# A change to a kernel

A Trainium2 kernel in Tile. Each change is traced through the code before it is run; then its result is given, and at the end why.

## The inputs

From the reference program:

~~~python
D_MODEL = 1024
BATCH = 1
SEQ = 1024
DEPTH = 1
D_MIX = D_MODEL
ATT_WIDTH = D_MIX // 2
SSD_WIDTH = D_MIX - ATT_WIDTH
HEAD_DIM = 64
N_Q_HEADS = ATT_WIDTH // HEAD_DIM
N_KV_HEADS = 2
Q_PER_KV = N_Q_HEADS // N_KV_HEADS
ROPE_AXIS_DIM = HEAD_DIM // 2
ROPE_THETA = 10000.0
Q_BLOCK = 128
GRID_W = 64
SSD_HEAD_DIM = 64
SSD_HEADS = SSD_WIDTH // SSD_HEAD_DIM
SSD_GROUPS = 2
HEADS_PER_GROUP = SSD_HEADS // SSD_GROUPS
D_STATE = 128
CONV_WIDTH = 5
CONV_CH = SSD_WIDTH + 2 * SSD_GROUPS * D_STATE
CHUNK = 128
N_DIRS = 2
D_FF = 2816
PLE_DIM = 256
N_NORMS = 4
ALPHA = (2.0 * DEPTH) ** 0.25
BETA = (8.0 * DEPTH) ** -0.25
SPLIT_SIZES = [N_Q_HEADS * HEAD_DIM, N_KV_HEADS * HEAD_DIM, N_KV_HEADS * HEAD_DIM,
               SSD_WIDTH, SSD_WIDTH, SSD_GROUPS * D_STATE, SSD_GROUPS * D_STATE,
               N_DIRS * SSD_HEADS]
IN_PROJ_WIDTH = sum(SPLIT_SIZES)
SPLIT_POINTS = [int(v) for v in np.cumsum(SPLIT_SIZES)[:-1]]
LN_EPS = 1e-5
RMS_EPS = 1e-6
~~~

The reference program's inputs, by name, type and shape:

~~~text
x: float32 [1, 1024, 1024]
p: float32 [1, 1, 1024, 256]
ln_g: float32 [1, 4, 1024]
ln_b: float32 [1, 4, 1024]
ffn1_w_in: float32 [1, 1024, 5632]
ffn1_w_out: float32 [1, 2816, 1024]
w_in: float32 [1, 1024, 2320]
q_norm: float32 [1, 64]
k_norm: float32 [1, 64]
conv_w: float32 [1, 5, 1024]
conv_b: float32 [1, 1024]
dt_bias: float32 [1, 2, 8]
a_log: float32 [1, 2, 8]
d_skip: float32 [1, 8]
ssd_norm: float32 [1, 512]
w_out: float32 [1, 1024, 1024]
ffn2_w_in: float32 [1, 1024, 5632]
ffn2_w_out: float32 [1, 2816, 1024]
ple_w: float32 [1, 256, 1024]
ple_gate_w: float32 [1, 1024, 1024]
ple_gate_b: float32 [1, 1024]
~~~

## The kernel

This version passes the check below. Parts that the changes do not touch are left out, as marked.

~~~python
import math
from contextlib import ExitStack, contextmanager
import numpy as np
import concourse.bass as bass
import concourse.tile as tile
from concourse import mybir
F32 = mybir.dt.float32
F32R = mybir.dt.float32r
BF16 = mybir.dt.bfloat16
AF = mybir.ActivationFunctionType
ALU = mybir.AluOpType
AX = mybir.AxisListType
PSUM = bass.MemoryType.PSUM
DRAM = bass.MemoryType.DRAM
P = 128
S = 1024
D = 1024
NT = S // P
KD = D // P
# ... lines 20 to 22 left out
HD = 64
NQ = 8
NKV = 2
SSDH = 8
ALPHA = 2.0 ** 0.25
# ... lines 28 to 30 left out
class Layer:
    def __init__(self, ctx, tc, I, out):
        self.ctx, self.tc, self.nc, self.I, self.out = ctx, tc, tc.nc, I, out
        self.const = ctx.enter_context(tc.tile_pool(name="const", bufs=1))
        self.big = ctx.enter_context(tc.tile_pool(name="big", bufs=2, space=PSUM))
        self.sm = ctx.enter_context(tc.tile_pool(name="sm", bufs=4, space=PSUM))
        self.dram = ctx.enter_context(tc.tile_pool(name="dram", bufs=1, space=DRAM))
        self.small = ctx.enter_context(tc.tile_pool(name="small", bufs=4))
        self.ring = ctx.enter_context(tc.tile_pool(name="ring", bufs=10))
        self.xp = ctx.enter_context(tc.tile_pool(name="xp", bufs=1))
        nc = self.nc
        self.ident = self.const.tile([P, P], F32, name="ident")
        self.mhalf = self.const.tile([P, 16], F32, name="mhalf")
        nc.gpsimd.memset(self.mhalf, -0.5)
        self.pend = []
    def psb(self):
        return self.big.tile([P, 1024], F32, name="big")
    def pss(self):
        return self.sm.tile([P, 512], F32, name="sm")
    @contextmanager
    def in_order(self, *engines):
        cur = self.nc.cur_bb
        traced = cur.bb.instructions
        last = traced[-1]
        yield
        assert self.nc.cur_bb is cur
        start = next(k for k in reversed(range(len(traced))) if traced[k] is last) + 1
        dep = mybir.DependencyInfo(mybir.DependencyClass.NoSync, mybir.DependencyReason.DATA)
        before = {}
        for i in traced[start:]:
            if i.engine in engines:
                if i.engine in before:
                    self.tc.add_manual_dep(i, before[i.engine].name, dep, reason="in_order")
                before[i.engine] = i
    def last(self, engine):
        traced = self.nc.cur_bb.bb.instructions
        return next(i for i in reversed(traced) if i.engine == engine)
    def behind(self, engine):
        return self.tc.issue_after(self.last(engine))
    def lo(self, out, full, hi, eng=None):
        (eng or self.nc.vector).tensor_tensor(out=out, in0=full, in1=hi.bitcast(F32), op=ALU.subtract)
    def open_raw(self, ctx, n):
        self.rp = ctx.enter_context(self.tc.tile_pool(name="rawp", bufs=n, side="right"))
    def raw(self, src, n=1024):
        r = self.rp.tile([P, 1024], F32, name="raw")
        self.nc.sync.dma_start(out=r[:, :n], in_=src)
# ... lines 77 to 82 stand in the diff
        return b
    def wload(self, src, pool=None):
        r = self.raw(src)
        return [self.split(r[:, i * 512:(i + 1) * 512], pool=pool) for i in range(2)]
    def mm3(self, ps, pairs):
        n = 3 * len(pairs)
        i = 0
        for (ah, al), (bh, bl) in pairs:
            for a, b in ((ah, bl), (al, bh), (ah, bh)):
                self.nc.tensor.matmul(ps, lhsT=a, rhs=b, start=(i == 0), stop=(i == n - 1))
                i += 1
    def newton(self, r, v, n):
        V = self.nc.vector
        t = self.small.tile([P, 16], F32, name="rs_t")[:, :n]
        V.tensor_tensor(out=t, in0=r, in1=r, op=ALU.mult)
        V.tensor_tensor(out=t, in0=t, in1=v, op=ALU.mult)
        V.tensor_scalar(out=t, in0=t, scalar1=-0.5, scalar2=1.5, op0=ALU.mult, op1=ALU.add)
        V.tensor_tensor(out=r, in0=r, in1=t, op=ALU.mult)
# ... lines 101 to 107 left out
    def tok(self, xT, t, ks=range(KD)):
        h, c = t // 4, slice((t % 4) * P, (t % 4 + 1) * P)
        return [tuple(x[:, k % 4, c] for x in xT[h][k // 4]) for k in ks]
# ... lines 111 to 116 left out
    def ln_stats(self, a, size=512):
        nc = self.nc
        n = D // size
# ... lines 120 to 139 stand in the diff
        nc.vector.tensor_scalar(out=v, in0=var, scalar1=scale, scalar2=LN_EPS / ALPHA ** 2, op0=ALU.mult, op1=ALU.add)
        nc.gpsimd.tensor_tensor(out=r, in0=v, in1=self.mhalf[:, :1], op=ALU.pow)
# ... lines 142 to 153 stand in the diff
        ms = [slice(i * (D // n), (i + 1) * (D // n)) for i in range(n)]
        def centre(m):
            V.scalar_tensor_tensor(out=a[:, m], in0=a[:, m], scalar=mv[:, 0:1], in1=gb[0][:, m], op0=ALU.subtract, op1=ALU.mult)
        centre(ms[0])
        V.scalar_tensor_tensor(out=t, in0=r, scalar=h, in1=r, op0=ALU.mult, op1=ALU.mult)
        V.scalar_tensor_tensor(out=s, in0=t, scalar=1.5, in1=r, op0=ALU.add, op1=ALU.mult)
# ... lines 160 to 163 left out
    def to_xT(self, a, xT, t, apart=False):
# ... lines 165 to 170 left out
        ps = [x.rearrange("p (k t) -> p k t", t=P) for x in ps]
# ... lines 172 to 174 left out
        for u in range(2):
            hi, lo = (x[:, :, c] for x in xT[t // 4][u])
            nc.scalar.copy(out=hi, in_=ps[u])
            self.lo(lo, ps[u], hi)
    def pop(self, n=1):
        for _ in range(n):
# ... lines 181 to 215 stand in the diff
    def right_sums(self, c, i, wo):
        nc, V = self.nc, self.nc.vector
        pool = c.enter_context(self.tc.tile_pool(name=f"wsum{i}", bufs=1))
        to = [self.dram.tile([4, P, 512], F32, name=f"wT{i}_{q}") for q in range(NP)]
        lo, hi = slice(0, 512), slice(512, 1024)
        made = []
        def store():
            for dst, src in made:
                nc.sync.dma_start(out=dst, in_=src)
            made.clear()
        def load(q):
            w1, w2 = (pool.tile([P, D], F32, name=n) for n in ("wr1", "wr2"))
            nc.sync.dma_start(out=w1, in_=wo[2 * q])
            nc.sync.dma_start(out=w2, in_=wo[2 * q + 1])
            return w1, w2, pool.tile([P, 512], F32, name="wt2")
        def sums(q, w1, w2, t):
# ... lines 232 to 237 left out
        tiles = {}
        def step(n):
            q = n // 2
            if n % 2:
                return sums(q, *tiles[q])
            with self.behind(mybir.EngineType.SP):
                store()
                if q < NP:
                    tiles[q] = load(q)
        return pool, to, [lambda n=n: step(n) for n in range(2 * NP + 1)]
    def left_factors(self, i, tmp):
        nc, V = self.nc, self.nc.vector
        hS = [self.dram.tile([7, P, 512], F32, name=f"hS{i}_{j}") for j in range(NP)]
        lo, hi = slice(0, 512), slice(512, 1024)
        even = []
        def store(f, h):
            def put(k, src):
                nc.sync.dma_start(out=hS[f // 2][k], in_=src)
            def combine(name, a, b, op=ALU.subtract):
                t = tmp.tile([P, 512], F32, name=name)
                V.tensor_tensor(out=t, in0=a, in1=b, op=op)
                return t
            if f % 2 == 0:
                put(0, h[:, lo])
                put(6, combine("h3", h[:, lo], h[:, hi]))
                even.append(h)
            else:
                e = even.pop()
                put(1, h[:, lo])
                put(3, h[:, hi])
                s1 = combine("h1", e[:, hi], h[:, hi], ALU.add)
                s2 = combine("h2", s1, e[:, lo])
                put(4, s1)
                put(2, s2)
                put(5, combine("h3", h[:, lo], s2))
        return hS, store
    def ffn_rest(self, X, tmp, to, blocks, p1, sg, between=(), G=None):
        between = list(between)
        nc = self.nc
        V, G, A = nc.vector, G or nc.gpsimd, nc.scalar
        b2, b1, b3, b22, b4 = blocks
        u2, u3, p5 = (tmp.tile([P, 512], F32, name=name) for name in ("u2", "u3", "p5"))
        V.tensor_tensor(out=u2, in0=p1, in1=self.product(b2, X["T2"]), op=ALU.add)
        if between:
            between.pop(0)()
        A.copy(out=p5, in_=self.product(b1, X["T1"]))
        if between:
            between.pop(0)()
        V.tensor_tensor(out=u3, in0=u2, in1=self.product(b3, X["T3"]), op=ALU.add)
        G.tensor_tensor(out=u2, in0=u2, in1=p5, op=ALU.add)
        G.tensor_tensor(out=p5, in0=u3, in1=p5, op=ALU.add)
        V.tensor_tensor(out=u3, in0=u3, in1=self.product(b22, X["T4"]), op=ALU.add)
        V.tensor_tensor(out=sg[:, 512:], in0=u2, in1=self.product(b4, X["B22"]), op=ALU.add)
        A.activation(out=sg, in_=sg, func=AF.Silu)
        V.tensor_tensor(out=sg[:, :512], in0=sg[:, :512], in1=u3, op=ALU.mult)
        V.tensor_tensor(out=sg[:, 512:], in0=sg[:, 512:], in1=p5, op=ALU.mult)
        to(sg)
    def ffn_h(self, X, wi, tmp, store, pre=(), done=0, aside=None, mark=None, raws=()):
        nc = self.nc
        def first(f):
            g, u = raws if f == done and raws else (self.raw(wi[f, 0]), self.raw(wi[f, 1]))
            p1, sg = pre[f] if f < len(pre) else self.ffn_first(X, tmp, tmp.tile([P, S], F32, name="sg"), g)
            return (g, u, tmp), p1, sg
# ... lines 301 to 315 left out
        self.slots = (self.slots + 1) % 8
        return self.xp.tile([P, 4, 512], F32R, name=names[self.slots])
    def ring_raw(self, src):
        r = self.ring.tile([P, 1024], F32, name="blk")
        self.nc.sync.dma_start(out=r, in_=src)
        return r
    def ffn_strassen(self, c, hS, wo, wT, acc, load, affine, hooks, last):
        nc = self.nc
        V, A = nc.vector, nc.scalar
        mp = c.enter_context(self.tc.tile_pool(name="macc", bufs=1))
        scale = 0.5 / ALPHA
        lo, hi = slice(0, 512), slice(512, 1024)
# ... lines 328 to 334 left out
            raws[n] = self.ring.tile([P, 2, 512], F32, name="blk")
            nc.sync.dma_start(out=raws[n][:, 0], in_=hS[j][k])
            nc.sync.dma_start(out=raws[n][:, 1], in_=right(j))
        def split(n):
            r = raws.pop(n)
            b = parts[n] = self.slot().rearrange("p (b l) c -> p b l c", l=2)
            A.copy(out=b[:, :, 0], in_=r)
            self.lo(b[:, :, 1], r, b[:, :, 0])
# ... lines 343 to 360 left out
        def behind(to):
            with self.behind(mybir.EngineType.SP):
                load(*C[to])
# ... lines 364 to 401 left out
    def ffn_y(self, c, i, x, hS, wo, wT, weights, after=None, xln=None):
# ... lines 403 to 406 left out
        acc = [pools[t // 4].tile([P, D], F32, name=f"acc{i}_{t}") for t in range(NT)]
# ... lines 408 to 418 left out
        self.slots = -1
# ... lines 420 to 450 left out
        def last(q):
            stats.append(self.ln_stats(acc[4 + q]))
            if q:
                norm(4 + q + q // 3)
# ... lines 455 to 461 left out
        nc, I = self.nc, self.I
        V, A = nc.vector, nc.scalar
        self.eD = self.dram.tile([NT, P, D], F32, name="eD")
        a = slice(0, 512)
        first = [pool.tile([P, 4, 512], F32, name=f"xET4{j}") for j in "hl"]
        first = [t[:, k] for t in first for k in range(4)]
# ... lines 468 to 470 left out
            r, b = first.pop(0), self.ring.tile([P, 2, 512], F32R, name="blk")
# ... lines 472 to 506 left out
        sg = [tmp.tile([P, S], F32, name="sg") for f in range(3)]
# ... lines 508 to 514 left out
        X = dict(B11=self.unit(0, 0), B21=self.unit(0, 1))
# ... lines 516 to 518 left out
        def put(name, k, src):
            return lambda: self.put(X, name, k, a, src)
# ... lines 521 to 524 left out
            def do():
                w[f, i] = self.split(sg[f][:, i * 512:(i + 1) * 512])
# ... lines 527 to 542 left out
        for i, ((t, n), work) in enumerate(zip(units, beside)):
# ... lines 544 to 546 left out
        work = []
        X["T1"], X["T3"], X["T4"] = self.unit(1, 0), rest("T3"), rest("T4")
        a11, a12, a21, a22 = (gu[:, i, j * 512:(j + 1) * 512] for i in range(2) for j in range(2))
        m = [tmp.tile([P, 512], F32, name=f"s{k + 1}") for k in range(4)]
        blocks0 = []
# ... lines 552 to 561 left out
            def do():
                X["B22"] = X["B22"] or self.unit(1, 1)
                self.put(X, "B22", k, a, r22[k])
            return do
        work += [b22(k) for k in range(4)]
        pre = []
        for f, n in enumerate((5, 6, 7)):
            p1 = tmp.tile([P, 512], F32, name="p1")
# ... lines 570 to 575 left out
        for do in work:
            do()
        return X, pre, blocks0
    def in_proj(self, c, xT):
        nc, tc, I = self.nc, self.tc, self.I
        vpool = c.enter_context(tc.tile_pool(name="qkv", bufs=1))
        V = vpool.tile([P, NT, NKV, 2, HD], F32R, name="V")
# ... lines 583 to 589 left out
        with ExitStack() as c2:
            self.xn_pool, wk = (c2.enter_context(tc.tile_pool(name=n, bufs=2)) for n in ("xturn", "xwork"))
# ... lines 592 to 605 left out
        ps = self.pss()
# ... lines 607 to 612 left out
    def q_weights(self):
        self.wq = [b for i in range(4) for b in self.wload(self.I["wq"][i])]
    def qq(self, t, xT):
        ps = self.pss()
# ... lines 617 to 622 left out
    def qkv_part(self, c, xT):
        nc, tc, I = self.nc, self.tc, self.I
        Q, K, V = self.qkv
        tabs = c.enter_context(tc.tile_pool(name="tabs", bufs=1))
        wk = c.enter_context(tc.tile_pool(name="qwork", bufs=2))
# ... lines 628 to 632 left out
        T = {}
# ... lines 634 to 636 left out
            T1 = tabs.tile([P, NT, HD], F32, name="T1")
            T2 = tabs.tile([P, NT, HD], F32, name="T2")
# ... lines 639 to 651 left out
        def rope(v, nh, m, ss, r, nm, t):
# ... lines 653 to 655 left out
            T1, T2 = (x[:, t] for x in T[nm])
# ... lines 657 to 664 left out
        NK = NKV * HD
        late = []
        def kv_front(t, ps):
            nc.vector.tensor_tensor(out=self.dt[:, t], in0=ps[:, 256:272], in1=dtb, op=ALU.add)
            vv = ps[:, NK:2 * NK].rearrange("p (g d) -> p g d", d=HD)
            st = norm(ps[:, :NK], NKV)
            nc.scalar.copy(out=V[:, t, :, 0], in_=vv)
            self.lo(V[:, t, :, 1], vv, V[:, t, :, 0])
# ... lines 673 to 679 stand in the diff
                for g in range(NKV):
                    for j in range(2):
                        nc.tensor.transpose(out=pt[:, g, j], in_=kd[:, g, j].rearrange("p a d -> p (a d)").bitcast(F32), identity=self.ident)
                nc.scalar.copy(out=K[:, :, :, t * P:(t + 1) * P], in_=pt)
            late.append(turn)
            return kd[:, :, 1], kn, kd[:, :, 0]
# ... lines 686 to 692 stand in the diff
                pt = self.psb().rearrange("p (h t) -> p h t", t=P)
                qv = qs.bitcast(F32)
                for hh in range(NQ):
                    nc.tensor.transpose(out=pt[:, hh], in_=qv[:, hh].rearrange("p a d -> p (a d)"), identity=self.ident)
                nc.scalar.copy(out=Q[:, :, t * P:(t + 1) * P], in_=pt)
# ... lines 698 to 705 stand in the diff
                self.lo(*los.pop())
            if backs:
                los.append(backs.pop()())
            if front:
                backs.append(lambda: back(t, st))
        tables("q", HD ** -0.5)
        for t in range(NT):
            ps = self.qq(t, xT)
            if t >= NT - 2:
                self.kv_weights(t - NT + 2)
# ... lines 716 to 725 stand in the diff
        return [b.rearrange("p l (k c) -> p l k c", c=P) for b in self.wload(self.I["wx"][j])]
    def xbc_half(self, w, xT, h, ps):
        self.mm3(ps, [((w[k // 4][:, 0, k % 4], w[k // 4][:, 1, k % 4]), tuple(x[:, k % 4] for x in xT[h][k // 4])) for k in range(KD)])
    def xbc_gemm(self, j, xT, n):
        w = self.xbc_weights(j)
# ... lines 731 to 741 stand in the diff
        self.xbn = self.dram.tile([NT, P, 768], F32, name="xbn")
        self.bcT = self.dram.tile([P, 4, S], F32, name="bcT")
        def conv(j, a, ps, c, n, o0, o1, first):
            if first:
                m = slice(max(c, o0), min(c + n, o1))
                nc.scalar.activation(out=a[:, m], in_=ps[:, m.start - c:m.stop - c], func=AF.Identity, bias=cw[:, j, 5:6], scale=cw[:, j, 2:3])
            for tap in (0, 1, 3, 4):
                d = tap - 2
                o = slice(max(o0, c - d), min(o1, c + n - d))
# ... lines 751 to 763 stand in the diff
                self.xbc_half(w, xT, 1, p1)
                self.pop(2)
                conv(j, a, p1, 512, 512, 0, 512, False)
                nc.scalar.activation(out=a[:, :512], in_=a[:, :512], func=AF.Silu)
# ... lines 768 to 774 left out
            if j < 6:
                xn = self.xn_pool.tile([P, NT, P], F32, name="xn_t")
                def turn(half, a=a, xn=xn, j=j):
                    pt = self.pss().rearrange("p (c t) -> p c t", t=P)
                    for q in range(4):
                        cc = half * 4 + q
                        nc.tensor.transpose(out=pt[:, q], in_=a[:, cc * P:(cc + 1) * P], identity=self.ident)
                    nc.scalar.copy(out=xn[:, half * 4:half * 4 + 4], in_=pt)
# ... lines 783 to 800 stand in the diff
        N16 = NT * 16
        def tmp(nm, dt=F32):
            return wk.tile([P, N16], dt, name=nm)
        x = self.dt.rearrange("p c j -> p (c j)")
        m, u, den, z, z2, p = (tmp(n) for n in ("pm", "pu", "pden", "pz", "pz2", "pp"))
        V.tensor_scalar(out=m, in0=x, scalar1=-1.0, scalar2=None, op0=ALU.mult)
        V.tensor_tensor(out=u, in0=m, in1=x, op=ALU.max)
        nc.scalar.activation(out=u, in_=u, func=AF.Exp, scale=-1.0)
        V.tensor_scalar(out=den, in0=u, scalar1=2.0, scalar2=None, op0=ALU.add)
        V.reciprocal(den, den)
        V.tensor_tensor(out=z, in0=u, in1=den, op=ALU.mult)
        V.tensor_tensor(out=z2, in0=z, in1=z, op=ALU.mult)
        V.tensor_scalar(out=p, in0=z2, scalar1=1.0 / 19, scalar2=None, op0=ALU.mult)
        for d in (17, 15, 13, 11, 9, 7, 5, 3):
            V.scalar_tensor_tensor(out=p, in0=p, scalar=1.0 / d, in1=z2, op0=ALU.add, op1=ALU.mult)
        V.scalar_tensor_tensor(out=p, in0=p, scalar=1.0, in1=z, op0=ALU.add, op1=ALU.mult)
        V.tensor_scalar(out=m, in0=x, scalar1=0.0, scalar2=None, op0=ALU.max)
        V.scalar_tensor_tensor(out=x, in0=p, scalar=2.0, in1=m, op0=ALU.mult, op1=ALU.add)
        A = self.bcast(wk, "pa", "a_log", 16)
# ... lines 820 to 830 left out
        ps = self.pss()
# ... lines 832 to 848 left out
        V.tensor_tensor(out=self.sdt, in0=self.sdt, in1=self.dt, op=ALU.mult)
# ... lines 850 to 856 left out
        nc.scalar.copy(out=FT[0], in_=pr[0:64, 0:256].rearrange("p (d l) -> p d l", d=2))
        V.tensor_tensor(out=FT[1], in0=FT[0], in1=pl[0:64, 0:256].rearrange("p (d l) -> p d l", d=2), op=ALU.subtract)
        for w in range(2):
            parts = wk.tile([64, 3, 2, P], BF16, name="Fparts")
            for i in range(3):
                V.tensor_copy(parts[:, i], FT[w])
                if i < 2:
# ... lines 864 to 870 stand in the diff
        ev = c.enter_context(tc.tile_pool(name="attev", bufs=1))
        pt_pool = c.enter_context(tc.tile_pool(name="ptp", bufs=1))
        units = [(qh, hp, hh) for qh in range(2) for hp in range(NQ // 2) for hh in range(2)]
        st = {}
        def scores(i):
            qh, hp, hh = units[i // 4]
            qt, h = i % 4, hp * 2 + hh
            if qt == 0:
# ... lines 879 to 882 left out
                st[qh, hp, hh] = [[p.tile([P, 4, 512], F32R, name=n) for n in names] for p, names in (
# ... lines 884 to 938 left out
        def normalise():
# ... lines 940 to 946 left out
            hi, lo = (x[:, hp] for x in mixT[qh][0])
# ... lines 948 to 950 left out
        for i in range(n + 8):
# ... lines 952 to 955 left out
            if (i - 6) % 4 == 1:
# ... lines 957 to 962 stand in the diff
                with self.behind(mybir.EngineType.Activation), self.behind(mybir.EngineType.DVE):
                    aside.pop(0)()
# ... lines 965 to 1007 left out
        nc, I, V = self.nc, self.I, self.nc.vector
        G = nc.gpsimd
# ... lines 1010 to 1013 left out
        rraw, mraw = (self.ring.tile([P, 8, P], F32, name="blk") for n in range(2))
# ... lines 1015 to 1033 left out
    def ssd_right(self, c, loaded, fillers):
        nc, tc = self.nc, self.tc
        V = nc.vector
        ep = c.enter_context(tc.tile_pool(name="sexp", bufs=2))
        two = c.enter_context(tc.tile_pool(name="stwo", bufs=2))
# ... lines 1039 to 1042 left out
        def front(ch):
# ... lines 1044 to 1049 left out
            E = []
# ... lines 1051 to 1065 left out
        def mid(ch, xb, bc, E, cb):
            y = two.tile([P, 512], F32, name="y", bufs=3)
            V.tensor_tensor(out=self.heads(y), in0=self.heads(xb[:, :512]), in1=self.per_head(dsk), op=ALU.mult)
            V.tensor_tensor(out=E[1], in0=E[1], in1=E[0], op=ALU.add)
            W = E[1]
            for g in range(2):
                V.tensor_tensor(out=W[:, 4 * g:4 * g + 4], in0=W[:, 4 * g:4 * g + 4], in1=cb[:, g].unsqueeze(1).broadcast_to([P, 4, P]), op=ALU.mult)
            return W, y
# ... lines 1074 to 1079 left out
        st = None
        F, B = {}, {}
# ... lines 1082 to 1099 left out
    def ssd_left(self, c, loaded, late, mixT, fillers):
        nc, tc = self.nc, self.tc
        V = nc.vector
        two = c.enter_context(tc.tile_pool(name="lwork", bufs=2))
# ... lines 1104 to 1109 left out
            y = two.tile([P, 512], F32, name="y2", bufs=4)
# ... lines 1111 to 1121 left out
        st = None
        load(0)
        load(1)
        waiting = []
        for ch in range(NT):
# ... lines 1127 to 1132 left out
            if ch < NT - 1:
                st = self.next_state(two, st, 0, ch, xb)
            if len(waiting) > 2:
                turn(*waiting.pop(0))
# ... lines 1137 to 1149 left out
            waiting.append((ch, y))
            if ch:
                fillers.pop(0)()
        turn(*waiting.pop(0))
# ... lines 1154 to 1162 stand in the diff
            nc.vector.scalar_tensor_tensor(out=a[:, m], in0=ps, scalar=1.0 / ALPHA, in1=a[:, m], op0=ALU.mult, op1=ALU.add)
    def gate(self, c, xT, turn, acc, wg, lnp):
        nc, tc, I = self.nc, self.tc, self.I
        wk = c.enter_context(tc.tile_pool(name="gwork", bufs=2))
        one = c.enter_context(tc.tile_pool(name="gone", bufs=1))
# ... lines 1168 to 1170 left out
        waiting = []
        for t in range(NT):
# ... lines 1173 to 1188 left out
            if waiting:
                waiting.pop()()
# ... lines 1191 to 1195 left out
            waiting.append(apply)
        waiting.pop()()
# ... lines 1198 to 1202 left out
        one = c.enter_context(tc.tile_pool(name=f"fw{i}", bufs=1))
# ... lines 1204 to 1209 left out
            def tile(self, shape, dt, name):
                if name == "sg":
                    return out.tile(shape, dt, name=name)
                if name in ("h1", "h2"):
                    return self.left.tile(shape, dt, name=name)
                if name in ("u2", "u3", "p5", "h3"):
                    return self.rest.tile(shape, dt, name=name)
                return one.tile(shape, dt, name=name, bufs=n if name == "p1" else 1)
        return Work()
    def run(self):
# ... lines 1220 to 1226 left out
        with ExitStack() as c:
# ... lines 1228 to 1231 left out
            hS, store = self.left_factors(0, tmp)
            wpool, wT, steps = self.right_sums(c, 0, I["wo1"])
            with self.in_order(mybir.EngineType.Activation, mybir.EngineType.DVE):
                X, pre, blocks0 = self.begin(pool, tmp, wpool)
# ... lines 1236 to 1238 left out
        with ExitStack() as c:
            rctx.close()
            def after(t, a):
                nc.sync.dma_start(out=y0[t], in_=a)
# ... lines 1243 to 1249 stand in the diff
            return
        self.open_raw(rctx, 2)
# ... lines 1252 to 1254 left out
        with ExitStack() as c:
            self.in_proj(c, xT)
# ... lines 1257 to 1268 stand in the diff
        self.yd = self.dram.tile([NT, P, 512], F32, name="yd")
        wm = [[], []]
        def weights(half):
# ... lines 1272 to 1287 left out
        late = sctx.enter_context(tc.tile_pool(name="slate", bufs=2))
# ... lines 1289 to 1306 left out
        acc = {}
        def resident(t):
            acc[t] = ap.tile([P, D], F32, name="acc1")
# ... lines 1310 to 1324 stand in the diff
            to = [x.rearrange("p (k t) -> p k t", k=4) for x in to or [acc[t], acc[t + 1]]]
            for u in range(n):
                F[t + u] = [x[:, :, u * P:(u + 1) * P] for x in to]
            if n == 2:
                ps = [self.psb().rearrange("p (k t) -> p k t", k=4) for h in range(2)]
            else:
                ps = self.psb()
                ps = [ps[:, m].rearrange("p (k t) -> p k t", k=4) for m in (lo, hi)]
            for u in range(n):
                for k in range(KD):
                    nc.tensor.transpose(out=ps[k // 4][:, k % 4, u * P:(u + 1) * P], in_=acc[t + u][:, k * P:(k + 1) * P], identity=self.ident)
            for k in range(KD):
                nc.scalar.activation(out=to[k // 4][:, k % 4], in_=ps[k // 4][:, k % 4], func=AF.Identity, scale=gT[:, k:k + 1], bias=bT[:, k:k + 1])
# ... lines 1338 to 1343 left out
        with ExitStack() as xc:
            pool = xc.enter_context(tc.tile_pool(name="xE", bufs=1))
            X = {n: [pool.tile([P, 4, 512], F32R, name=f"xE{n}{j}") for j in "hl"] for n in ("T1", "T2", "T3")}
# ... lines 1347 to 1354 left out
            g0, u0 = w(0, 0), w(0, 1)
            sgs = [tmp.tile([P, S], F32, name="sg") for f in range(3)]
# ... lines 1357 to 1438 stand in the diff
            _, wT, steps = self.right_sums(xc, 1, I["wo2"])
            self.ffn_h(X, I["wi2"], tmp, store, pre, 1, steps, mark[0], (g1, u1))
        with ExitStack() as c:
            rctx.close()
            acc, xT, wg, tp, turn = self.ffn_y(c, 2, lambda t: y2[t], hS, I["wo2"], wT, [I["wg"][0, k] for k in range(4)], xln=1)
# ... lines 1444 to 1450 left out
def host_arrays(inputs):
    f = {k: np.asarray(v, np.float32) if np.asarray(v).dtype == np.float32 else np.asarray(v) for k, v in inputs.items()}
    c = np.ascontiguousarray
    A = {}
# ... lines 1455 to 1475 left out
    def two(m):
        return c(m.reshape(4, 2, P, 512).transpose(0, 2, 1, 3).reshape(4, P, 1024))
# ... lines 1478 to 1515 left out
def kernel(**inputs):
# ... lines 1517 to 1520 left out
    for name, a in host_arrays(inputs).items():
        arrays[f"in_{name}_dram"] = a
        I[name] = nc.dram_tensor(f"in_{name}_dram", a.shape, mybir.dt.from_np(a.dtype), kind="ExternalInput").ap()
# ... lines 1524 to 1528 left out
~~~

## The check

Each version is built for the chip and then run in the instruction-level simulator with its race detector on. The run must end, and the outputs must be finite and agree with the reference within bounds. A version can fail by a data race, a semaphore race, a deadlock, NaN or inf, wrong values, a read of memory that it has not written, or a refusal by the build. The simulator fills memory that was never written with NaN and refuses most reads of bytes that still belong to an earlier tile. Tile gives a tile its slot at its first write; tiles of one tag take their slots in the order in which the code first writes them, while other ready work may be reordered; a deadlock over slots is found when the kernel is built. The race detector takes semaphore waits and drains, with what follows from them, as order. Queue order serves between TensorE's matmuls and transposes, except in the row-tile case below; on another engine it does not order a compute instruction's write after an earlier compute instruction's read, whatever the distance. It also counts as data races, when nothing orders them, two engines on one PSUM bank and 32-partition quadrant, reads included; two matmuls from different row tiles of one tiling mode into one bank and quadrant; and two Pool instructions in which different Q7 cores both read or both write the same 16 partitions, the cores being counted from each operand's start partition. A wait on an engine's compute instruction covers its earlier compute instructions. Most reads of SBUF or PSUM bytes last written under another tensor's name are refused, padding included.

## Change 1, to the kernel above

~~~diff
--- before.py
+++ after.py
@@ -77,6 +77,10 @@
         return r
     def split(self, src, n=512, pool=None, eng=None):
         return self.split_into((pool or self.ring).tile([P, 2, 512], F32R, name="blk"), src, n, eng)
+    def split_later(self, src):
+        b = self.ring.tile([P, 2, 512], F32R, name="blk")
+        self.nc.scalar.copy(out=b[:, 0], in_=src)
+        return b, lambda: self.lo(b[:, 1], src, b[:, 0])
     def split_into(self, b, src, n=512, eng=None):
         self.nc.scalar.copy(out=b[:, 0, :n], in_=src)
         self.lo(b[:, 1, :n], src, b[:, 0, :n], eng)
@@ -120,20 +124,13 @@
         st = self.small.tile([P, 4, 6], F32, name="ln_st")[:, :n]
         for i in range(n):
             nc.vector.bn_stats(st[:, i], a[:, i * size:(i + 1) * size])
+        return self.ln_rest(st, a)
+    def ln_part(self, st, a, i):
+        self.nc.vector.bn_stats(st[:, i], a[:, i * 512:(i + 1) * 512])
+    def ln_rest(self, st, a):
         k = self.small.tile([P, 8], F32, name="ln_k")
-        nc.vector.bn_aggr(k[:, 0:2], st)
+        self.nc.vector.bn_aggr(k[:, 0:2], st)
         return self.ln_root(a, k, k[:, 1:2], 1.0)
-    def ln_stats_act(self, a, junk):
-        nc = self.nc
-        st = self.small.tile([P, 4, 6], F32, name="ln_st")[:, 0, 0:4]
-        k = self.small.tile([P, 8], F32, name="ln_k")
-        nc.scalar.activation(out=a, in_=a, func=AF.Identity, accum_out=st[:, 0:1])
-        nc.scalar.mul(st[:, 1:2], st[:, 0:1], -1.0 / D)
-        for i in range(2):
-            nc.scalar.activation(out=junk, in_=a[:, i * 512:(i + 1) * 512], func=AF.Square, bias=st[:, 1:2], accum_out=st[:, 2 + i:3 + i])
-        nc.vector.tensor_scalar(out=k[:, 0:1], in0=st[:, 0:1], scalar1=1.0 / D, scalar2=None, op0=ALU.mult)
-        nc.vector.tensor_tensor(out=k[:, 1:2], in0=st[:, 2:3], in1=st[:, 3:4], op=ALU.add)
-        return self.ln_root(a, k, k[:, 1:2], 1.0 / D)
     def ln_root(self, a, k, var, scale):
         nc = self.nc
         v, r, h = k[:, 2:3], k[:, 3:4], k[:, 4:5]
@@ -142,12 +139,16 @@
         nc.vector.tensor_scalar(out=h, in0=v, scalar1=-0.5, scalar2=None, op0=ALU.mult)
         return a, k
     def ln_scale(self, a, k):
+        self.ln_factors(k)
+        self.ln_shift(a, k)
+    def ln_shift(self, a, k):
+        self.nc.scalar.activation(out=a, in_=a, func=AF.Identity, scale=k[:, 6:7], bias=k[:, 7:8])
+    def ln_factors(self, k):
         V = self.nc.vector
         mv, r, h, t, s, m = k[:, 0:2], *(k[:, i:i + 1] for i in range(3, 8))
         V.scalar_tensor_tensor(out=t, in0=r, scalar=h, in1=r, op0=ALU.mult, op1=ALU.mult)
         V.scalar_tensor_tensor(out=s, in0=t, scalar=1.5, in1=r, op0=ALU.add, op1=ALU.mult)
         V.scalar_tensor_tensor(out=m, in0=mv[:, 0:1], scalar=-1.0, in1=s, op0=ALU.mult, op1=ALU.mult)
-        self.nc.scalar.activation(out=a, in_=a, func=AF.Identity, scale=s, bias=m)
     def ln_apply(self, a, k, gb, n=1):
         V = self.nc.vector
         mv, r, h, t, s = k[:, 0:2], *(k[:, i:i + 1] for i in range(3, 7))
@@ -181,35 +182,37 @@
             if self.pend:
                 self.pend.pop(0)()
     def put(self, X, name, k, c, src):
+        self.put_later(X, name, k, c, src)()
+    def put_later(self, X, name, k, c, src):
         hi, lo = X[name]
         self.nc.scalar.copy(out=hi[:, k, c], in_=src)
-        self.lo(lo[:, k, c], src, hi[:, k, c])
+        return lambda: self.lo(lo[:, k, c], src, hi[:, k, c])
     def product(self, w, x):
         ps = self.pss()
         wv = w.rearrange("p l (k c) -> p l k c", c=P)
         self.mm3(ps, [((wv[:, 0, k], wv[:, 1, k]), (x[0][:, k], x[1][:, k])) for k in range(4)])
         return ps
     def mixed_sums(self, g, u, tmp, G):
+        left, steps = self.mixed_steps(g, u, tmp, G)
+        for do in steps:
+            do()
+        return left
+    def mixed_steps(self, g, u, tmp, G):
         a11, a12, a21, a22 = g[:, :512], g[:, 512:], u[:, :512], u[:, 512:]
         s1, s2, s3, s4 = (tmp.tile([P, 512], F32, name=f"s{i + 1}") for i in range(4))
-        G.tensor_tensor(out=s1, in0=a21, in1=a22, op=ALU.add)
-        G.tensor_tensor(out=s2, in0=s1, in1=a11, op=ALU.subtract)
-        G.tensor_tensor(out=s3, in0=a11, in1=a21, op=ALU.subtract)
-        G.tensor_tensor(out=s4, in0=a12, in1=s2, op=ALU.subtract)
-        return s2, s1, s3, a22, s4
+        return (s2, s1, s3, a22, s4), [
+            lambda: G.tensor_tensor(out=s1, in0=a21, in1=a22, op=ALU.add),
+            lambda: G.tensor_tensor(out=s2, in0=s1, in1=a11, op=ALU.subtract),
+            lambda: G.tensor_tensor(out=s3, in0=a11, in1=a21, op=ALU.subtract),
+            lambda: G.tensor_tensor(out=s4, in0=a12, in1=s2, op=ALU.subtract)]
     def gate_blocks(self, g):
         return [self.split(g[:, i * 512:(i + 1) * 512]) for i in range(2)]
-    def ffn_first(self, X, tmp, sg, g, between=None, mid=None, end=None):
+    def ffn_first(self, X, tmp, sg, g):
+        w = self.gate_blocks(g)
+        p = [self.product(w[i], X[b]) for i, b in enumerate(("B11", "B21"))]
+        return self.first_kept(tmp, sg, p)
+    def first_kept(self, tmp, sg, p):
         p1 = tmp.tile([P, 512], F32, name="p1")
-        w = g if isinstance(g, list) else self.gate_blocks(g)
-        if between:
-            between()
-        p = []
-        for i, b in enumerate(("B11", "B21")):
-            p.append(self.product(w[i], X[b]))
-            for work in (mid, end)[i:i + 1]:
-                if work:
-                    work()
         self.nc.scalar.copy(out=p1, in_=p[0])
         self.nc.vector.tensor_tensor(out=sg[:, :512], in0=p1, in1=p[1], op=ALU.add)
         return p1, sg
@@ -673,7 +676,7 @@
             return st
         def kv_back(t, st):
             kn = rope(*st, "k", t).unsqueeze(2).broadcast_to([P, NKV, 2, HD])
-            kd = wk.tile([P, NKV, 2, 2, HD], F32R, name="qs", bufs=3)
+            kd = wk.tile([P, NKV, 2, 2, HD], F32R, name="qs", bufs=4)
             nc.scalar.copy(out=kd[:, :, 0], in_=kn)
             def turn():
                 pt = self.pss().rearrange("p (g j t) -> p g j t", g=NKV, j=2)
@@ -686,7 +689,7 @@
         def q_front(t, ps):
             return norm(ps, NQ)
         def q_back(t, st):
-            qs = wk.tile([P, NQ, 2, HD], F32R, name="qs", bufs=3)
+            qs = wk.tile([P, NQ, 2, HD], F32R, name="qs", bufs=4)
             qn = rope(*st, "q", t)
             nc.scalar.copy(out=qs[:, :, 0], in_=qn)
             def turn():
@@ -698,8 +701,8 @@
             late.append(turn)
             return qs[:, :, 1], qn, qs[:, :, 0]
         backs, los = [], []
-        def step(t, ps, front, back):
-            if len(late) > 1 or not front:
+        def step(t, ps, front, back, keep=1):
+            if len(late) > keep or not front:
                 late.pop(0)()
             st = front(t, ps) if front else None
             if los:
@@ -716,10 +719,10 @@
             step(t, ps, q_front, q_back)
         for t in range(NT):
             ps = self.kv(t, xT)
-            step(t, ps, kv_front, kv_back)
+            step(t, ps, kv_front, kv_back, 2)
             if t == 0:
                 tables("k", 1.0)
-        self.pend += [lambda: step(NT, None, None, None)] * 3
+        self.pend += [lambda: step(NT, None, None, None)] * 4
         self.x0 = self.xbc_gemm(0, xT, 1)
         assert not late and not backs and not los
     def xbc_weights(self, j):
@@ -731,11 +734,12 @@
         ps = self.psb()
         for h in range(2):
             self.xbc_half(w, xT, h, ps[:, h * 512:(h + 1) * 512])
-            if h or n == 1:
+            if n == 1 or n and h:
                 self.pop(2)
         return ps
     def xbc_part(self, c, wk, xT, prep):
         nc, tc, I = self.nc, self.tc, self.I
+        zwk = c.enter_context(tc.tile_pool(name="zwork2", bufs=1))
         tabs = c.enter_context(tc.tile_pool(name="xtab", bufs=1))
         cw = tabs.tile([P, 8, 6], F32, name="cw")
         nc.sync.dma_start(out=cw, in_=I["cw"])
@@ -751,13 +755,14 @@
                 if o.start < o.stop:
                     nc.vector.scalar_tensor_tensor(out=a[:, o], in0=ps[:, o.start + d - c:o.stop + d - c], scalar=cw[:, j, tap:tap + 1], in1=a[:, o], op0=ALU.mult, op1=ALU.add)
         for j in range(8):
-            a = wk.tile([P, S], F32, name="conv")
+            a = wk.tile([P, S], F32, name="conv", bufs=3)
             if j < 7:
-                ps = self.x0 if j == 0 else self.xbc_gemm(j, xT, 2)
+                ps = self.x0 if j == 0 else self.xbc_gemm(j, xT, 2 if j > 1 else 0)
                 conv(j, a, ps, 0, S, 0, S, True)
                 nc.scalar.activation(out=a, in_=a, func=AF.Silu)
             else:
                 w = self.xbc_weights(j)
+                self.wz = [b for k in range(4) for b in self.wload(I["wz"][k])]
                 p0, p1 = self.pss(), self.pss()
                 self.xbc_half(w, xT, 0, p0)
                 conv(j, a, p0, 0, 512, 0, 512, True)
@@ -783,18 +788,38 @@
                     if half:
                         nc.sync.dma_start(out=self.xbn[:, :, j * P:(j + 1) * P].rearrange("c t d -> t c d"), in_=xn)
                 self.pend += [lambda t=turn: t(0), lambda t=turn: t(1)]
+        self.z_tile(NT - 2, self.z_product(NT - 2, xT), zwk)
+    def z_product(self, t, xT):
+        ps = self.pss()
+        self.mm3(ps, [(x, (w[:, 0], w[:, 1])) for x, w in zip(self.tok(xT, t), self.wz)])
+        return ps
+    def z_tile(self, t, ps, wk):
+        z = wk.tile([P, 512], F32, name="z")
+        self.nc.scalar.activation(out=z, in_=ps, func=AF.Silu)
+        self.nc.sync.dma_start(out=self.zd[t], in_=z)
     def z_part(self, c, xT, turn, between):
-        nc, tc = self.nc, self.tc
-        wk = c.enter_context(tc.tile_pool(name="zwork", bufs=2))
+        wk = c.enter_context(self.tc.tile_pool(name="zwork", bufs=2))
         self.zd = self.dram.tile([NT, P, 512], F32, name="zd")
-        for t in range(NT):
-            ps = self.pss()
-            self.mm3(ps, [(x, (w[:, 0], w[:, 1])) for x, w in zip(self.tok(xT, t), self.wz)])
+        for t in range(NT - 2):
+            ps = self.z_product(t, xT)
             turn(t + 3)
             between(t)
-            z = wk.tile([P, 512], F32, name="z")
-            nc.scalar.activation(out=z, in_=ps, func=AF.Silu)
-            nc.sync.dma_start(out=self.zd[t], in_=z)
+            self.z_tile(t, ps, wk)
+    def z_last(self, xT, aside):
+        nc, V = self.nc, self.nc.vector
+        ps = self.z_product(NT - 1, xT)
+        r = self.ring.tile([P, 1024], F32, name="blk")
+        z, e = r[:, :512], r[:, 512:]
+        nc.scalar.copy(out=z, in_=ps)
+        nc.scalar.activation(out=e, in_=ps, func=AF.Exp, scale=-1.0)
+        def one_more():
+            V.tensor_scalar(out=e, in0=e, scalar1=1.0, scalar2=None, op0=ALU.add)
+        def invert(m):
+            V.reciprocal(e[:, m], e[:, m])
+        def silu():
+            V.tensor_tensor(out=z, in0=z, in1=e, op=ALU.mult)
+            nc.sync.dma_start(out=self.zd[NT - 1], in_=z)
+        aside += [one_more, *(lambda m=slice(i * P, (i + 1) * P): invert(m) for i in range(4)), silu]
     def ssd_prep(self, wk):
         nc, tc, I = self.nc, self.tc, self.I
         V = nc.vector
@@ -864,7 +889,7 @@
                     V.tensor_tensor(out=FT[w], in0=FT[w], in1=parts[:, i], op=ALU.subtract)
             for d in range(2):
                 nc.sync.dma_start(out=self.sc[w][d].rearrange("i c h l -> (c h) i l"), in_=parts[:, :, d])
-    def attention(self, c, mixT, aside):
+    def attention(self, c, mixT, aside, begin):
         nc, tc = self.nc, self.tc
         Q, K, V = self.qkv
         pp = c.enter_context(tc.tile_pool(name="prob", bufs=2))
@@ -957,6 +982,8 @@
                 normalise()
             if ps is not None:
                 softmax(i, ps)
+            if i == 1:
+                begin()
             for a in los:
                 self.lo(*a)
             if i >= 8 and aside:
@@ -1154,9 +1181,9 @@
         for w, filler in zip(waiting, fillers):
             filler()
             turn(*w)
-    def out_proj(self, t, half, wm, mixT, a):
+    def out_proj(self, t, half, wm, mixT, a, ns=(0, 1)):
         nc = self.nc
-        for n in range(2):
+        for n in ns:
             m = slice(n * 512, (n + 1) * 512)
             ps = self.pss()
             self.mm3(ps, [(x, (w[n][:, 0], w[n][:, 1])) for x, w in zip(self.tok(mixT, t, range(half * 4, half * 4 + 4)), wm)])
@@ -1243,7 +1270,7 @@
                 if stop == 1:
                     nc.sync.dma_start(out=self.out[t * P:(t + 1) * P, :], in_=a)
             _, xT, self.wz, _, turn = self.ffn_y(c, 0, lambda t: I["x"][t * P:(t + 1) * P, :], hS, I["wo1"], wT, [I["wz"][k] for k in range(4)], after)
-            self.z_part(c, xT, turn, lambda t: self.q_weights() if t == 4 else None)
+            self.z_part(c, xT, turn, lambda t: self.q_weights() if t == 3 else None)
             self.pop(8)
         rctx.close()
         if stop == 1:
@@ -1257,12 +1284,15 @@
             rctx.close()
             with self.behind(mybir.EngineType.SP):
                 tabs = self.ssd_tables(tables)
-            early = [self.ring_raw(I["wm"][k]) for k in range(4)]
-            splits = [lambda i=i, r=r: blocks0.append(self.split(r[:, i * 512:(i + 1) * 512])) for i in range(2) for r in early]
-            blocks0 = []
+            blocks0, aside = [], []
+            def begin():
+                self.z_last(xT, aside)
+                early = [self.ring_raw(I["wm"][k]) for k in range(4)]
+                aside.extend(tabs)
+                aside.extend(lambda i=i, r=r: blocks0.append(self.split(r[:, i * 512:(i + 1) * 512])) for i in range(2) for r in early)
             mixT = [[self.unit(h, 0)] for h in range(2)]
             with ExitStack() as c2:
-                self.attention(c2, mixT, tabs + splits)
+                self.attention(c2, mixT, aside, begin)
         self.open_raw(rctx, 2)
         y1 = self.dram.tile([NT, P, D], F32, name="y1")
         y2 = self.dram.tile([NT, P, D], F32, name="y2")
@@ -1310,15 +1340,27 @@
             attention_half(t, acc[t])
             if t == NT - 1:
                 weights(1)
-        junk = []
+        class Row:
+            def __init__(row, t):
+                if t < 3:
+                    acc[t] = ap.tile([P, D], F32, name="acc1")
+                    nc.sync.dma_start(out=acc[t], in_=y1[t])
+                row.t, row.a = t, acc[t]
+                row.st = self.small.tile([P, 4, 6], F32, name="ln_st")[:, :2]
+            def half(row, n):
+                self.out_proj(row.t, 1, wm[1], mixT, row.a, (n,))
+                self.ln_part(row.st, row.a, n)
+            def root(row):
+                row.k = self.ln_rest(row.st, row.a)[1]
+            def factors(row):
+                self.ln_factors(row.k)
+            def shift(row):
+                self.ln_shift(row.a, row.k)
+                nc.sync.dma_start(out=y2[row.t], in_=row.a)
         def mixed(t):
-            if t < 3:
-                acc[t] = ap.tile([P, D], F32, name="acc1")
-                nc.sync.dma_start(out=acc[t], in_=y1[t])
-            a = acc[t]
-            self.out_proj(t, 1, wm[1], mixT, a)
-            self.ln_scale(*(self.ln_stats_act(a, junk.pop()) if junk else self.ln_stats(a)))
-            nc.sync.dma_start(out=y2[t], in_=a)
+            r = Row(t)
+            for step in (lambda: r.half(0), lambda: r.half(1), r.root, r.factors, r.shift):
+                step()
         F = {}
         lo, hi = slice(0, 512), slice(512, 1024)
         def flip(t, n=2, to=None):
@@ -1357,82 +1399,114 @@
             for f in (1, 2):
                 w(f, 0, sgs[f])
             def put(name, t, src, n=1):
-                self.put(X, name, slice(0, 4), slice((t % 4) * P, (t % 4 + n) * P), src)
+                return self.put_later(X, name, slice(0, 4), slice((t % 4) * P, (t % 4 + n) * P), src)
             def plain(t):
-                for i, name in enumerate(("B11", "B21")):
-                    put(name, t, acc[t + i].rearrange("p (k t) -> p k t", k=4), 2)
+                for do in [put(name, t, acc[t + i].rearrange("p (k t) -> p k t", k=4), 2) for i, name in enumerate(("B11", "B21"))]:
+                    do()
+            def sub(out, x, y):
+                V.tensor_tensor(out=out, in0=x, in1=y, op=ALU.subtract)
             class Sums:
-                def __init__(self, t):
-                    self.t, (self.a12, self.a22), (self.a11, self.a21) = t, F[t], F[t - 4]
-                def first(self):
-                    V.tensor_tensor(out=self.a11, in0=self.a12, in1=self.a11, op=ALU.subtract)
-                    self.t2 = tmp.tile([P, 512], F32, name=("u3", "u2")[self.t % 2]).rearrange("p (k t) -> p k t", t=P)
-                    V.tensor_tensor(out=self.t2, in0=self.a22, in1=self.a11, op=ALU.subtract)
-                    put("T2", self.t, self.t2)
-                    V.tensor_tensor(out=self.a21, in0=self.a21, in1=self.t2, op=ALU.subtract)
-                def second(self):
-                    put("T1", self.t, self.a11)
-                def third(self):
-                    V.tensor_tensor(out=self.a12, in0=self.a22, in1=self.a12, op=ALU.subtract)
-                    put("T3", self.t, self.a12)
-                def fourth(self):
-                    put("T4", self.t, self.a21)
-                def last(self):
-                    put("B22", self.t, self.a22)
+                def __init__(s, t, t2):
+                    s.t, (s.a12, s.a22), (s.a11, s.a21), s.t2 = t, F[t], F[t - 4], t2.rearrange("p (k t) -> p k t", t=P)
+                def one(s):
+                    sub(s.a11, s.a12, s.a11)
+                    return put("T1", s.t, s.a11)
+                def two(s):
+                    sub(s.t2, s.a22, s.a11)
+                    return put("T2", s.t, s.t2)
+                def three(s):
+                    sub(s.a12, s.a22, s.a12)
+                    return put("T3", s.t, s.a12)
+                def four(s):
+                    sub(s.a21, s.a21, s.t2)
+                    return put("T4", s.t, s.a21)
+                def last(s):
+                    return put("B22", s.t, s.a22)
+            def in_turn(steps):
+                waiting = None
+                for step in steps:
+                    do = step()
+                    if waiting:
+                        waiting()
+                    waiting = do
+                waiting()
+            def gate(g):
+                return zip(*[self.split_later(g[:, m]) for m in (lo, hi)])
+            def later(*dos):
+                for do in dos:
+                    do()
+            def first(w, mid=None):
+                p = [self.product(w[0], X["B11"])]
+                if mid:
+                    mid()
+                return p + [self.product(w[1], X["B21"])]
             flip(2)
-            plain(0)
-            mixed(5)
-            plain(2)
-            junk.append(tmp.tile([P, 512], F32, name="s4"))
-            mixed(6)
-            flip(4)
-            s = {t: Sums(t) for t in (4, 5)}
-            for t in (4, 5):
-                s[t].first()
-            mixed(7)
-            w0 = self.gate_blocks(g0)
-            for t in (4, 5):
-                s[t].second()
-            w1 = self.gate_blocks(sgs[1])
-            blocks0 = {3: self.split(u0[:, hi])}
+            blocks0 = {}
+            pre = []
             X["T4"] = self.unit(1, 1)
-            def last_but_one():
+            with self.in_order(mybir.EngineType.Activation, mybir.EngineType.DVE):
+                plain(0)
+                plain(2)
+                r5, r6, r7 = (Row(t) for t in (5, 6, 7))
+                r5.half(0)
+                r5.half(1)
+                r5.root()
+                left, sums = self.mixed_steps(g0, u0, tmp, V)
+                later(*sums[:2])
+                r5.factors()
+                r5.shift()
+                r6.half(0)
+                sums[2]()
+                r7.half(0)
+                sums[3]()
+                w0, lo0 = gate(g0)
+                w1, lo1 = gate(sgs[1])
+                later(*lo0)
+                r6.half(1)
+                r6.root()
+                flip(4)
+                later(*lo1)
+                r6.factors()
+                r6.shift()
+                r7.half(1)
+                r7.root()
+                w2, lo2 = gate(sgs[2])
+                blocks0[3], lo3 = self.split_later(left[3])
+                s = {t: Sums(t, tmp.tile([P, 512], F32, name=n)) for t, n in ((4, "u3"), (5, "u2"))}
+                t14 = s[4].one()
+                r7.factors()
+                r7.shift()
+                t24 = s[4].two()
+                t15 = s[5].one()
+                t25 = s[5].two()
+                p0 = first(w0, lambda: None)
+                later(*lo2, t24, t25, t14)
+                pre.append(self.first_kept(tmp, sgs[0], p0))
                 flip(6, 1, [acc[6][:, m] for m in (lo, hi)])
-                s[6] = Sums(6)
-                s[6].first()
-                s[6].second()
-            def last():
-                flip(7, 1, [tmp.tile([P, 512], F32, name=n) for n in ("h3", "p5")])
-                s[7] = Sums(7)
-                s[7].first()
-            pre = [self.ffn_first(X, tmp, sgs[0], w0, mid=last_but_one, end=last)]
-            w2 = self.gate_blocks(sgs[2])
-            pre.append(self.ffn_first(X, tmp, sgs[1], w1))
-            with self.in_order(mybir.EngineType.Activation, mybir.EngineType.DVE):
-                left = self.mixed_sums(g0, u0, tmp, V)
+                later(t15, lo3)
+                p1 = first(w1, lambda: flip(7, 1, [acc[7][:, m] for m in (lo, hi)]))
+                s.update({t: Sums(t, tmp.tile([P, 512], F32, name=n)) for t, n in ((6, "h3"), (7, "p5"))})
+                in_turn([s[6].one, s[6].two, s[7].one, s[7].two])
+                pre.append(self.first_kept(tmp, sgs[1], p1))
                 for i in (0, 1):
-                    blocks0[i] = self.split(left[i])
-                s[7].second()
-                pre.append(self.ffn_first(X, tmp, sgs[2], w2))
+                    blocks0[i], do = self.split_later(left[i])
+                    do()
+                p2 = first(w2)
+                in_turn([s[t].three for t in range(4, NT)])
+                pre.append(self.first_kept(tmp, sgs[2], p2))
                 for i in (2, 4):
-                    blocks0[i] = self.split(left[i])
+                    blocks0[i], do = self.split_later(left[i])
+                    do()
+                in_turn([s[t].four for t in range(4, NT)])
             blocks0 = [blocks0[i] for i in range(5)]
             g1, u1 = w(1, 0), w(1, 1)
             mark = []
-            def thirds():
-                with self.behind(mybir.EngineType.Activation), self.behind(mybir.EngineType.DVE):
-                    for t in range(4, NT):
-                        s[t].third()
-                    s[NT - 1].last()
             def rests():
                 with self.behind(mybir.EngineType.Activation), self.behind(mybir.EngineType.DVE):
-                    for t in range(4, NT):
-                        s[t].fourth()
-                        if t < NT - 1:
-                            s[t].last()
+                    in_turn([s[t].last for t in range(4, NT)])
                 mark.append(self.last(mybir.EngineType.DVE))
             hS, store = self.left_factors(1, tmp)
-            self.ffn_rest(X, tmp, lambda h: store(0, h), blocks0, *pre[0], between=(thirds, rests), G=V)
+            self.ffn_rest(X, tmp, lambda h: store(0, h), blocks0, *pre[0], between=(rests,), G=V)
             actx.close()
             self.open_raw(rctx, 4)
             tmp.all()
~~~

### Trace

1. Hunks in order.
 - `split_later`: one ring "blk" tile; the low half is written by a returned closure.
 - LN helpers: `ln_part`, `ln_rest`, `ln_factors` and `ln_shift` split out; `ln_stats_act` removed.
 - `put_later`, `mixed_steps`, `first_kept`: the same arithmetic in pieces.
 - "qs" goes from 3 to 4 bufs; `step(..., keep)` uses keep 2 for kv; four pending steps replace three.
 - `xbc_gemm` pops nothing at j=1; "conv" gets 3 bufs; pool `zwork2` is new; `wz` is reloaded at j=7.
 - z tiles 0..5 in `z_part`, 6 at the end of `xbc_part`, 7 in `z_last` inside attention.
 - `attention(..., begin)`; `out_proj(ns)`; `Row`; the second FFN's start rewritten under `in_order`.

2. Does the qkv pipeline drain before `assert not late and not backs and not los`? In the q steps with keep 1, t=7 ends with late=[q5,q6], los=[q6], backs=[q7]. In kv0, 2>2 is false, so nothing pops; lo q6 runs, back q7 gives late=[q5,q6,q7]. In kv1, q5 is turned, lo q7 runs, k0 is added. A middle trip, kv4, pops one and adds one. After kv7: late=[k4,k5,k6], los=[k6], backs=[k7]. The four None steps do this: turn k4, lo k6, back k7; turn k5, lo k7; turn k6; turn k7. `xbc_gemm(0, xT, 1)` has `n == 1` at both h, so it pops 2+2=4. Everything empties, and each lo precedes its turn. At most three "qs" tiles await a turn when one is made, so 4 slots suffice.

3. Are all conv turns popped? j=0..5 push 12. j=1 has n=0, so `n == 1 or n and h` is false. j=2..6 pop 2 each (10), and j=7's `self.pop(2)` pops the last 2. Thus `xbn` is complete. Tile a0 is turned at j=2's gemm, before a2 is written; at j=7, a5 is turned after conv has begun on a7 while a6 may live, which makes three. "conv" with 3 bufs holds that.

4. Does the ring (10 slots) survive the reloaded `wz`? At j=7, `w` holds 2 and `wz` 4×2=8, giving 10. The j=7 products do not depend on `wz`, so `w` frees. `ssd_tables` then takes rraw and mraw: 8+2=10. The next blk in order is `r` in `z_last`; its first write reads ps, after the last matmul that reads `wz`, which frees 8. Then r+2+4 early=7. The asides run silu, then tabs, then splits. Without r, rraw and mraw, the splits peak at 4 raws plus 5 blocks =9. There is no cycle in the printed code.

5. Is `xT` still valid in `z_last`? `mixT` units are created before it, in tags that `xT` may share. A slot is taken at first write, and the write to `mixT` comes in `normalise`, after `begin()` at i==1. The older tile's release depends on all its accessors, the z product included. That closes it.

6. Is tile 7 written right? `z` receives ps and `e` receives exp(-ps); then +1, reciprocal over 4×128=512 columns, then z·e, which is Silu. All bytes of r that are read are written first. ACT may read PSUM, and the DVE operands are SBUF. `zd[7]` is stored before the SSD stages that follow attention. The aside list is extended in place at i=1, before the first pop at i>=8. Whether 64 or so trips exhaust tabs+14 items rests on left-out lines; the addition is six.

7. `z_part` now calls `turn(3)`..`turn(8)` rather than up to 10. NT is 8, so tile indices end at 7, and `turn(8)` occurs at t=5. The body of `turn` is left out. Nothing printed needs turns 9 and 10.

8. LN pieces: `Row.st` is [:, :2] of "ln_st". half(0) and half(1) write st[:,0] and st[:,1], each after `out_proj` writes those 512 columns. `root` aggregates both. Three rows need 3 ln_st and 3 ln_k of 4 slots. `ln_factors` writes k[:,6] and k[:,7], which `ln_shift` reads. Rows 5..7 have `acc` already, as only t<3 reloads.

9. Could `in_order` on ACT and DVE deadlock over the ring? `wm[1]` has 4 k-blocks for each n, which is 8 if they sit in the ring. Its n=0 blocks are last read in `r7.half(0)`, before `gate(g0)` and `gate(sgs[1])`, which need 4 slots. Even with g0 and u0 in the ring, 8+2-4+4=10. `w2` and `blocks0[3]` come after `r7.half(1)`, which frees the other 4: 2+4+3=9. `blocks0[0]` and `[1]` follow the w0 products, so there is room. The order places every slot's last reader before the writer that needs it.

10. PSUM: each `first` holds two "sm" tiles until `first_kept`, and the third call follows the second's evacuation. `flip(4)` takes both "big" tiles; `flip(6)` and `flip(7)` take one each. For its PSUM slots PE waits only on earlier ACT/DVE reads. No cycle follows.

11. Deferred low halves: does any source change too early? lo0 and lo1 run before p0; lo2 runs before `first_kept(tmp, sgs[2], p2)` overwrites sgs[2], and lo1 before sgs[1] is written. lo3 runs with t15. t14, t24, t25 and t15 are all called. Nothing alters a11 or t2 after `one` and `two`.

12. Sums: `one` makes a11=a12-a11, `two` t2=a22-a11, `three` a12=a22-a12 after `one` has read a12, `four` a21-t2, `last` a22. These match the old values. t2 now lives until `four`, so four names are used: u3, u2, h3, p5. `ffn_rest` and `store` rewrite those tags only later, and the in-order chain puts `four` before them.

13. `flip(7, 1, acc[7])` writes over its own source. All 8 transposes are traced before the activations, and the y2 store reads acc[7] after `shift`; Tile tracks both as write-after-read, so the overwrite waits. T1, T2, T3 and T4 are complete for t=4..7 before `ffn_rest`; B22 comes in `rests`, popped before `product(b4, X["B22"])`, and it fills mark[0].

14. `X["T4"] = self.unit(1, 1)` is now created before rows 5..7 read `mixT`. Its first write is in `four`, after `r7.half(1)`. This closes as in step 5.

15. Space: growth is 4 KiB for "qs", 4 KiB for "conv" and 2 KiB for `zwork2`. The totals rest on left-out pools and cannot be formed.

16. Weighing: no printed line yields a fault. The riskiest new access is the ring under `in_order` and `wz`, exactly full at 10; `r6.half(0)` and `r7.half(0)` before the gates close the one, the z product before `r` the other. What remains is space, and hidden bodies such as `turn`. The forecast is a pass.

Verdict before the run: it passes the check (chance of passing: 76 in 100).

### Result

The version passed the check. It also gave the right result on a Trainium2 chip.

## Why change 1 passed

A near version deadlocked:

~~~text
DeadlockException: Deadlock detected!
Tile u2_11572 (needed by I-11588, InstTensorTensor from kernel.py::283) is waiting for a slot of tag 'u2' (without tag= or offset=, a tile's tag is its name) of pool 'fx1' (bufs=1); all of that tag's slots are held by u2_11377.
Tile p5_11574 (needed by I-11622, InstTensorCopy from kernel.py::286) is waiting for a slot of tag 'p5' (without tag= or offset=, a tile's tag is its name) of pool 'fx1' (bufs=1); all of that tag's slots are held by p5_11458.
If the tiles on a line above must be live at the same time, raise bufs= for their tag or give some of them another tag.
[cut]
~~~

From that version to this one:

~~~diff
--- before.py
+++ after.py
@@ -1485,6 +1485,6 @@
                 flip(6, 1, [acc[6][:, m] for m in (lo, hi)])
                 later(t15, lo3)
-                p1 = first(w1, lambda: flip(7, 1, [tmp.tile([P, 512], F32, name=n) for n in ("h3", "p5")]))
-                s.update({t: Sums(t, acc[7][:, m]) for t, m in ((6, lo), (7, hi))})
+                p1 = first(w1, lambda: flip(7, 1, [acc[7][:, m] for m in (lo, hi)]))
+                s.update({t: Sums(t, tmp.tile([P, 512], F32, name=n)) for t, n in ((6, "h3"), (7, "p5"))})
                 in_turn([s[6].one, s[6].two, s[7].one, s[7].two])
                 pre.append(self.first_kept(tmp, sgs[1], p1))
@@ -1498,4 +1498,5 @@
                     blocks0[i], do = self.split_later(left[i])
                     do()
+                in_turn([s[t].four for t in range(4, NT)])
             blocks0 = [blocks0[i] for i in range(5)]
             g1, u1 = w(1, 0), w(1, 1)
@@ -1503,5 +1504,5 @@
             def rests():
                 with self.behind(mybir.EngineType.Activation), self.behind(mybir.EngineType.DVE):
-                    in_turn([s[t].four for t in range(4, NT)] + [s[t].last for t in range(4, NT)])
+                    in_turn([s[t].last for t in range(4, NT)])
                 mark.append(self.last(mybir.EngineType.DVE))
             hS, store = self.left_factors(1, tmp)
~~~

The place most likely to break is the one-slot tags "u2" and "p5". `Sums` for t=5 keeps its `t2` in "u2"; `four` is its last reader (`sub(s.a21, s.a21, s.t2)`). `ffn_rest` writes a new "u2" in its first `V.tensor_tensor(out=u2, ...)`, before it calls `between.pop(0)()`.

In this version `in_turn([s[t].four for t in range(4, NT)])` is traced before `ffn_rest`, so every reader of the old tile precedes the new write and does not wait for it.

In the near version `four` stood in `rests`, under `self.behind(mybir.EngineType.DVE)`. The last DVE instruction there is the new "u2" add, likely I-11588. It needs the slot held by u2_11377; that tile's release waits for `four`; `four` is queued behind the add. That is the cycle. The rule is Tile's: a slot frees only after all its tile's accessors; the message shows the new tile waiting for that slot.

The "p5" line likely follows from it: p5_11458 held `flip(7)`'s output, read by `last` in the same `rests`. Now `acc[7]` holds that output, and "h3" and "p5" hold `t2`, done with at `four`. Whether the "p5" placement alone would deadlock was not run.

The trace in hindsight. The forecast was right. Step 12 decided it: it saw that `t2` lives until `four` and that `ffn_rest` reuses the tags. One reason there is false: "the in-order chain puts `four` before them". `in_order` links only instructions traced inside its `with`, and `ffn_rest` stands outside; the old tile's release orders `four` before the new write. Step 16 put the main risk in the ring; the near version broke in "u2" and "p5".

Recounted and holding: step 2's four drains, step 3's 12 pops, step 4's peak of 9. Steps 7, 9 and 15 rested on left-out lines (`turn`, `weights`, the pools); the pass settles their doubts about turns, ring slots and space.

To carry over. When a tile in a one-slot tag is kept for a later read, check that the read is traced before the tag's next write; a reader queued with `behind` after that write closes a cycle.
